# A change to a kernel

A Trainium2 kernel in Tile. Each change is traced through the code before it is run; then its result is given, and at the end why.

## The inputs

From the reference program:

~~~python
D_MODEL = 2048
BATCH = 1
SEQ = 512
DEPTH = 1
CHUNK = 64
HEAD_DIM = 128
N_HEADS_SB = 8
N_HEADS_FOX = 8
W_SB = N_HEADS_SB * HEAD_DIM
W_FOX = N_HEADS_FOX * HEAD_DIM
MIX_WIDTH = W_SB + W_FOX
IN_COLS = 3 * W_SB + 3 * W_FOX + N_HEADS_FOX
D_FF = 4 * D_MODEL
Q_BLOCK = 128
EPS = 1e-6
kernel_name = "hybrid_stickbreaking_fox_block"
_drawn_inputs = setup_inputs
def setup_inputs(seed: int = 0) -> dict:
    key = jax.random.key(seed)
    ks = jax.random.split(key, 12)
    f32 = jnp.float32
    x = jax.random.normal(ks[0], (BATCH, SEQ, D_MODEL), f32)
    g_attn = 1.0 + 0.05 * jax.random.normal(ks[1], (DEPTH, D_MODEL), f32)
    w_in = jax.random.normal(ks[2], (DEPTH, D_MODEL, IN_COLS), f32) * D_MODEL ** -0.5
    b_f = jax.random.uniform(ks[3], (DEPTH, N_HEADS_FOX), f32, 1.0, 4.0)
    g_out_sb = 1.0 + 0.05 * jax.random.normal(ks[4], (DEPTH, W_SB), f32)
    g_out_fox = 1.0 + 0.05 * jax.random.normal(ks[5], (DEPTH, W_FOX), f32)
    w_out = jax.random.normal(ks[6], (DEPTH, MIX_WIDTH, D_MODEL), f32) * MIX_WIDTH ** -0.5
    g_mlp = 1.0 + 0.05 * jax.random.normal(ks[7], (DEPTH, D_MODEL), f32)
    w_up = jax.random.normal(ks[8], (DEPTH, D_MODEL, D_FF), f32) * D_MODEL ** -0.5
    w_down = jax.random.normal(ks[9], (DEPTH, D_FF, D_MODEL), f32) * D_FF ** -0.5
    g_final = 1.0 + 0.05 * jax.random.normal(ks[10], (D_MODEL,), f32)
    return {"x": x, "g_attn": g_attn, "w_in": w_in, "b_f": b_f,
            "g_out_sb": g_out_sb, "g_out_fox": g_out_fox, "w_out": w_out,
            "g_mlp": g_mlp, "w_up": w_up, "w_down": w_down, "g_final": g_final}
def setup_inputs(seed=0):
    import zlib
    import numpy as np
    out = dict(_drawn_inputs(seed))
    spreads = {}
    factors = {}
    for name, (base, spread) in spreads.items():
        noise = np.random.default_rng([zlib.crc32(name.encode()), seed]).standard_normal(out[name].shape)
        drawn = base * np.exp(spread * noise) if base else spread * noise
        out[name] = __import__('jax').numpy.asarray(drawn.astype(out[name].dtype))
    for name, factor in factors.items():
        out[name] = (out[name] * factor).astype(out[name].dtype)
    return out
~~~

## The kernel

This version passes the check below. Parts that the changes do not touch are left out, as marked.

~~~python
from contextlib import ExitStack
import concourse.bass as bass
import concourse.tile as tile
from concourse import mybir
from concourse._compat import with_exitstack
from concourse.masks import make_identity
F32 = mybir.dt.float32
F32R = mybir.dt.float32r
AF = mybir.ActivationFunctionType
ALU = mybir.AluOpType
PSUM = bass.MemoryType.PSUM
P = 128
NT = 512
TB = NT // P
D = 2048
KC = D // P
NH = 8
DFF = 4 * D
EPS = 1e-6
SCALE = P ** -0.5
NEG = -1.0e30
WSB = NH * P
O1 = 6 * WSB
NU = DFF // P // 2
OFF_Q = [896, 1024, 512, 0]
OFF_T = [0, 512, 1024, 896]
@with_exitstack
def block_kernel(ctx, tc, x, g_attn, w_in, b_f, g_out_sb, g_out_fox, w_out, g_mlp, w_up, w_down, g_final, y):
# ... lines 29 to 33 left out
    cp = ctx.enter_context(tc.tile_pool(name="const", bufs=1))
    wp = ctx.enter_context(tc.tile_pool(name="w", bufs=3))
    cp.tile([P, 96], F32, name="pad0")
    pad = ctx.enter_context(tc.tile_pool(name="pad", bufs=1, side="right"))
    pad.tile([P, 120], F32, name="pad2")
    mixp_cm = tc.tile_pool(name="mix", bufs=1, side="right", reuse_waits="tile")
    mixp = mixp_cm.__enter__()
    mixed = mixp.tile([P, 2 * NH, NT], F32, name="mixed")
    up_cm = tc.tile_pool(name="u", bufs=1, side="right", reuse_waits="tile")
    up = up_cm.__enter__()
    dp = ctx.enter_context(tc.tile_pool(name="dp", bufs=1, space=bass.MemoryType.DRAM))
    acc_cms = [tc.tile_pool(name=f"acc{c}", bufs=2, space=PSUM, reuse_waits="tile") for c in "ab"]
    accs = [cm.__enter__() for cm in acc_cms]
    acc_turn = [0]
    class acc:
        @staticmethod
        def tile(*args, **kwargs):
            acc_turn[0] += 1
            return accs[1 - acc_turn[0] % 2].tile(*args, **kwargs)
    lows, last_heads = [None], [None] * 5
    def split(hi, lo, src, scale=None):
        if scale is None:
            ins = act.copy(hi, src)
            lows[0] = dve.tensor_tensor(lo, src, hi.bitcast(F32), op=ALU.subtract)
        else:
            ins = act.mul(hi, src, scale)
            lows[0] = dve.scalar_tensor_tensor(lo, src, scale, hi.bitcast(F32), op0=ALU.mult, op1=ALU.subtract)
        return ins
    more_parts, turn = [], [0]
    def hi_lo(n):
        turn[0] += 1
        i = turn[0] % (3 + len(more_parts))
        if i >= 3:
            return [w[:, :n] for w in more_parts[i - 3]()]
        return [wp.tile([P, 2 * NT], F32R, tag=f"w{c}", name=f"w{c}")[:, :n] for c in "hl"]
    def load_w(src, a, b):
        raw = wp.tile([P, a, b], F32, tag="wraw", name="wraw")
        src = src if isinstance(src, list) else [src]
# ... lines 72 to 81 left out
    def mm3(out, sh, sl, mh, ml, first, last):
        pe.matmul(out, sh, mh, start=first, stop=False, skip_group_check=True)
        pe.matmul(out, sh, ml, start=False, stop=False, skip_group_check=True)
        return pe.matmul(out, sl, mh, start=False, stop=last, skip_group_check=True)
    def rsqrt(out, v, a, b):
        act.activation(a, v, AF.Ln)
        act.activation(a, a, AF.Exp, scale=-0.5)
        dve.scalar_tensor_tensor(b, a, -0.5, v, op0=ALU.mult, op1=ALU.mult)
        dve.tensor_tensor(b, b, a, op=ALU.mult)
        dve.scalar_tensor_tensor(out, b, 1.5, a, op0=ALU.add, op1=ALU.mult)
    def row_rstd(ss, name):
        v = cp.tile([P, TB], F32, name=name + "v")
        dve.tensor_reduce(v, ss, axis=mybir.AxisListType.X, op=ALU.add)
        dve.tensor_scalar(v, v, 1.0 / D, EPS, op0=ALU.mult, op1=ALU.add)
        a = cp.tile([P, TB], F32, name=name + "a")
        b = cp.tile([P, TB], F32, name=name + "b")
        rsqrt(v, v, a, b)
        return v
    def along_free(trp, r, wide):
        for t in range(TB):
            dve.tensor_copy(wide[:, t * P:(t + 1) * P], r[:, t:t + 1].to_broadcast([P, P]))
        ps = trp.tile([P, NT], F32, tag="tr", name="trb")
        for t in range(TB):
            pe.transpose(ps[:, t * P:(t + 1) * P], wide[:, t * P:(t + 1) * P], ident)
        return ps
    def u_tile(c):
        return tuple(up.tile([P, NT], F32R, tag=f"u{p}{c}", name=f"u{p}") for p in "hl")
    ident = cp.tile([P, P], F32, name="ident")
    make_identity(nc, ident)
    g_rows = cp.tile([KC, P], F32, name="g_rows")
    act.dma_start(g_rows, g_attn[0].rearrange("(h p) -> h p", p=P))
    act.preload_act_table_set("natural_log_exp_and_others")
    g_in = cp.tile([P, KC], F32, name="g_in")
    g_rest = cp.tile([P, KC + 2 * NH], F32, name="g_rest")
    g_up, g_sb, g_fx = g_rest[:, :KC], g_rest[:, KC:KC + NH], g_rest[:, KC + NH:]
    bf = cp.tile([P, NH], F32, name="bf")
    cp.tile([P, 16], F32, name="pad1")
    sums = cp.tile([P, TB, 4], F32, name="ss1")
    ss1, last_sum, before_last = sums[:, :, :2], sums[:, 0, 2:3], sums[:, 1, 2:3]
    ss2 = cp.tile([P, TB, 4], F32, name="ss2")
    ss3 = cp.tile([P, TB, 4], F32, name="ss3")
    wsums = dp.tile([P, NH // 2, 4, 2, 2, NT], F32, name="wsums")
    whigh = dp.tile([P, NH // 2, 2, NT], F32, name="whigh")
    wraws = [dp.tile([P, NH // 2, 2, 2, NT], F32, name=f"wraws{p}") for p in (1, 2)]
    A_ORDER = (1, 4, 5, 6, 2, 7, 3)
    ROOMS = [f"f{c}{p}" for c in "hl" for p in A_ORDER]
    EARLY = [ROOMS[i] for i in (0, 1, 2, 3, 12, 13, 6, 7)]
    form1 = ctx.enter_context(tc.tile_pool(name="form1", bufs=1, reuse_waits="tile"))
    with tc.tile_pool(name="att", bufs=1, side="right", reuse_waits="tile") as at:
        utri = at.tile([P, P], F32R, name="utri")
        onesr = at.tile([P, P], F32R, name="onesr")
        h4 = [[form1.tile([P, 4, NT], F32R, tag=EARLY[2 * i + j], name=f"h{c}{i}") for j, c in enumerate("HL")] for i in range(KC // 4)]
        hH, hL = ([h4[k // 4][c][:, k % 4, :] for k in range(KC)] for c in range(2))
        xq = x.rearrange("(t p) c -> p t c", p=P)
        def transpose_x(k, trp):
            c, i = divmod(k, 4)
            ps = trp.tile([P, NT], F32, tag="tr", name="tr")
            for t in range(TB):
                pe.transpose(ps[:, t * P:(t + 1) * P], mixed[:, 4 * c + t, i * P:(i + 1) * P], ident)
            return split(hH[k], hL[k], ps, g_in[:, k:k + 1])
        def accumulate_v(c0, m, steps, prepare=None, more=None, pool_=None):
            per = NT // m
            banks = [(acc if pool_ is None else pool_).tile([P, NT], F32, tag="acc", name="accv")
                     for _ in range(2 if more is not None else TB // per)]
            if more is not None:
                banks += [more.tile([P, NT], F32, tag="more", name="accm") for _ in range(2)]
# ... lines 148 to 161 left out
        def take_v(ps, pairs=1):
            vs = [tuple(at.tile([P, TB, 2 * P], F32R, tag=f"v{c}", name=f"v{c}", bufs=3) for c in "hl") for _ in range(pairs)]
            for t in range(TB):
                for i, (vh, vl) in enumerate(vs):
                    split(vh[:, t, :], vl[:, t, :], ps[t][:, i * 2 * P:(i + 1) * 2 * P], r1[:, t:t + 1])
                    last_heads[2] = lows[0]
            return vs
        def project_q(c0, c, rb):
            ps = acc.tile([P, NT], F32, tag="acc", name="accq")
# ... lines 171 to 176 left out
            f = at.tile([P, NT], F32, tag="uh4", name="qf")
# ... lines 178 to 181 left out
        def wide(name, dt=F32):
            return at.tile([P, 1280], dt, tag=name, name=name)
        def scores(q, k):
            s = atp.tile([P, 1536], F32, tag="s", name="s")
            for i in (3, 2, 0, 1):
                n = (i + 1) * P
                qs = slice(i * P, (i + 1) * P)
                mm3(s[:, OFF_Q[i]:OFF_Q[i] + n], q[0][:, qs], q[1][:, qs], k[0][:, :n], k[1][:, :n], i != 0, True)
            return s[:, :1280]
        def rows(w):
            return [w[:, OFF_Q[i]:OFF_Q[i] + (i + 1) * P] for i in range(TB)]
        def causal(w, op, fill):
            for d, n in ((w[:, P:1280].rearrange("p (a b) -> p a b", b=384)[:, :, 256:], 3), (w[:, 896:1024], 1)):
                pool.affine_select(out=d, in_=d, compare_op=op, fill=fill, base=0,
                                   pattern=[[0, n], [-1, P]] if n > 1 else [[-1, P]], channel_multiplier=1)
        def weigh(h, v, hc, w, gv, left=2):
            pt = atp.tile([P, 1536], F32, tag="s", name="pt")
# ... lines 199 to 205 left out
            if left == 0:
                oq = atp.tile([P, 1536], F32, tag="s", name="oq")
                o, q = oq[:, :NT], oq[:, NT:2 * NT]
            else:
                o, q = atp.tile([P, NT], F32, tag="o", name="o"), None
# ... lines 211 to 214 left out
            if left == 0:
                os_, ra = (at.tile([P, NT], F32, name=f"{c}_last") for c in ("os", "ra"))
            else:
                os_ = at.tile([P, NT], F32, tag="ul4", name="os")
                ra = at.tile([P, NT], F32, tag="uh5", name="ra")
            if left == 1:
                n1 = at.tile([P, 2 * NT], F32, tag="vh", name="n1", bufs=3)
                n2 = at.tile([P, 2 * NT], F32R, tag="vl", name="n2", bufs=3)
# ... lines 223 to 229 left out
            if q is None:
                q = atp.tile([P, NT], F32, tag="o", name="ssq")
# ... lines 232 to 250 left out
        def attend_fox(h, v, hc, q, k):
            ck = atp.tile([P, NT], F32, tag="o", name="ck")
            pe.matmul(ck, nsel[:, h, :], ckT, start=True, stop=True)
            cb = at.tile([P, NT], F32, tag="ul5", name="cb")
# ... lines 255 to 260 left out
            ml = at.tile([P, P], F32, tag="ml", name="ml")
# ... lines 262 to 273 left out
        def v_columns(h):
            return 2 * WSB + h * P if h < NH else o0 + 2 * WSB + (h - NH) * P
        with tc.tile_pool(name="tr0", bufs=2, space=PSUM) as trp:
            def columns(out, v, n):
                ps = trp.tile([P, NT], F32, tag="tr", name="trg")
                pe.transpose(ps[:, :n], v, ident[:n, :n])
                dve.tensor_copy(out, ps[:, :n])
            def column_vectors(out, *rows):
                n = sum(r.shape[0] for r in rows)
                v = at.tile([n, P], F32, tag="rows", name="rows")
                i = 0
                for r in rows:
                    act.dma_start(v[i:i + r.shape[0], :], r)
                    i += r.shape[0]
                columns(out, v, n)
            X_AT = {0: 1, 1: 1, 2: 2, 4: 2, 6: 2, 8: 4, 12: 4}
            xb = mixed.rearrange("p (c t) n -> p c t n", t=TB)
            def prepare(k, step):
                if k in X_AT:
                    c, i = divmod(k, 4)
# ... lines 294 to 310 left out
            psr = along_free(trp, r1, at.tile([P, NT], F32, tag="uh4", name="rw"))
            rb = at.tile([P, NT], F32, name="rb")
            rbq = at.tile([P, NT], F32, name="rbq")
            act.copy(rb, psr)
            act.mul(rbq, psr, SCALE)
            s = at.tile([P, P], F32, tag="uh5", name="tri")
# ... lines 317 to 319 left out
            one = at.tile([P, P], F32, tag="ul5", name="one")
            pool.memset(one, 1.0)
            dve.tensor_copy(onesr, one)
            nsel = at.tile([P, NH, P], F32R, name="nsel")
# ... lines 324 to 329 left out
        with tc.tile_pool(name="attp", bufs=1, space=PSUM, reuse_waits="tile") as atp:
            fl = at.tile([P, TB, NH], F32, name="fl")
            chl = at.tile([P, TB, P], F32, name="chl")
            pool.memset(chl, 0.0)
            cr = at.tile([P, TB, NH], F32R, name="cr")
            cq = at.tile([P, TB, NH], F32, name="cq")
            lf = at.tile([P, TB, 2 * NH], F32R, name="lf")
            fe = at.tile([P, TB, NH], F32, name="fe")
# ... lines 338 to 345 left out
            cps = atp.tile([P, TB, 2 * NH], F32, tag="o", name="cps")
# ... lines 347 to 355 left out
            cT = atp.tile([P, NT], F32, tag="o", name="cT")
            for t in range(TB):
                pe.transpose(cT[:, t * P:(t + 1) * P], chl[:, t, :], ident)
            ckT = at.tile([P, NT], F32R, name="ckT")
            act.copy(ckT, cT)
            def sums_of_weights(m):
                b = mixed[:, :NH].rearrange("p (q a) n -> p q (a n)", a=2)
                sp.dma_start(b.rearrange("p (s j) c -> p s j c", s=2),
                             w_out[2 * m * P:2 * (m + 1) * P].rearrange("(s p) (j c) -> p s j c", s=2, j=2))
                b11, b12, b21, b22 = (b[:, i] for i in range(4))
                for w, raw in zip(wraws, (b11, b21)):
                    both = at.tile([P, 2, NT], F32R, tag="thi", name="tboth")
                    split(both[:, 0], both[:, 1], raw[:, :NT])
                    sp.dma_start(w[:, m // 2, :, m % 2], both.bitcast(F32))
                dve.tensor_tensor(b11, b12, b11, op=ALU.subtract)
                dve.tensor_tensor(b12, b22, b12, op=ALU.subtract)
                dve.tensor_tensor(b22, b22, b11, op=ALU.subtract)
                dve.tensor_tensor(b21, b21, b22, op=ALU.subtract)
                t2 = b22[:, :NT]
                hi = at.tile([P, 2, NT], F32R, tag="thi", name="thi")[:, 0]
                act.copy(hi, t2)
                dve.tensor_tensor(t2.bitcast(F32R), t2, hi.bitcast(F32), op=ALU.subtract)
                sp.dma_start(whigh[:, m // 2, m % 2], hi.bitcast(F32))
                sp.dma_start(wsums[:, m // 2, :, :, m % 2], b.rearrange("p q (d c) -> p q d c", d=2))
            for n in range(0, 2 * NH, 2):
                def project(i):
                    h = order[n + i]
                    e = (o0 if h >= NH else 0) + h % NH * P
                    return project_q(e, 2 * i, rbq), project_q(e + WSB, 2 * i + 1, rb)
                def attend(i, qk):
                    h = order[n + i]
                    with tc.high_priority():
                        (attend_fox if h >= NH else attend_sb)(h % NH, v, i, *qk)
                qk = [project(0), project(1)]
# ... lines 390 to 392 left out
                if n == 2 * NH - 2:
                    ps = accumulate_v([v_columns(order[n])], 2 * P, [4] * 4, pool_=accs[1])
                    with tc.high_priority():
                        vs = take_v(ps)
                elif n % 4 == 2:
                    c = [v_columns(order[n + i]) for i in (0, 2)]
                    vs = take_v(accumulate_v(c[:1] if c[1] == c[0] + 2 * P else c, 4 * P, [2] * 8), 2)
                v = vs.pop(0)
                for i in range(2):
                    attend(i, qk[i])
# ... lines 403 to 405 left out
    form2 = ctx.enter_context(tc.tile_pool(name="form2", bufs=1, reuse_waits="tile"))
    class form:
        @staticmethod
        def tile(*args, tag, **kwargs):
            return (form1 if tag in EARLY else form2).tile(*args, tag=tag, **kwargs)
    G_ORDER = (1, 2, 6, 5, 7, 3, 4)
    G = {p: [form.tile([P, NH, 2 * P], F32R, tag=ROOMS[2 * i + c], name=f"g{p}") for c in range(2)]
         for i, p in enumerate(G_ORDER)}
    F = {p: [None, None] for p in A_ORDER}
    def f_parts(p, a):
        t_ = F[p][a // 2 % 2]
        return [t_[:, a // 4 * 2 + a % 2, c, :] for c in range(2)]
    def f_both(p, a):
        return F[p][a // 2 % 2][:, a // 4 * 2 + a % 2].rearrange("p c n -> p (c n)")
    PAIRS = (0, 1, 4, 5, 6, 7, 2, 3)
    sm = ctx.enter_context(tc.tile_pool(name="sm", bufs=2, reuse_waits="tile"))
    xp_cm = tc.tile_pool(name="xp", bufs=1, reuse_waits="tile")
    xp = xp_cm.__enter__()
    ops, turns = ExitStack(), ExitStack()
    trp = turns.enter_context(tc.tile_pool(name="tr1", bufs=2, space=PSUM, side="right", reuse_waits="tile"))
    xd = [dp.tile([P, TB, NT], F32, name=f"xd{n}") for n in range(4)]
    def a_form(p, c, out, s=None):
        a11, a21, a12, a22 = (c[:, :, i, j:j + 2 * P] for i in range(2) for j in (0, 2 * P))
        s = a22 if s is None else s
        if p == 5:
            dve.tensor_tensor(s, a21, a22, op=ALU.add)
        if p == 6:
            dve.tensor_tensor(s, s, a11, op=ALU.subtract)
        if p == 7:
            dve.tensor_tensor(a21, a11, a21, op=ALU.subtract)
        if p == 3:
            dve.tensor_tensor(a12, a12, s, op=ALU.subtract)
        split(*out, {1: a11, 2: a12, 5: s, 6: s, 4: a22, 7: a21, 3: a12}[p])
    class Unit:
        def __init__(self, u):
            self.u = u
            cols = slice(2 * u * P, 2 * (u + 1) * P)
            rows_ = w_up.rearrange("(a i p) f -> i p a f", i=2, p=P)
            self.rows = rows_[0][:, :, cols], rows_[1][:, :, cols]
            self.b = []
            if u >= 2:
                self.load(0)
                self.load(1)
            self.A = None
            self.both = u >= 2
        def load(self, i, a=slice(0, KC // 2)):
            if a.start == 0:
                self.raw = rw.tile([P, KC // 2, 2 * P], F32, tag="rw", name="wu")
                self.b.append([self.raw[:, :, j * P:(j + 1) * P] for j in range(2)])
            sp.dma_start(self.raw[:, a], self.rows[i][:, a])
        def parts(self, p):
            (b11, b12), (b21, b22) = self.b
            if p == 5:
                dve.tensor_tensor(b11, b12, b11, op=ALU.subtract)
            if p == 6:
                dve.tensor_tensor(b11, b22, b11, op=ALU.subtract)
            if p == 4:
                dve.tensor_tensor(b21, b21, b11, op=ALU.subtract)
            if p == 7:
                dve.tensor_tensor(b12, b22, b12, op=ALU.subtract)
            hi, lo = (w.rearrange("p (a b) -> p a b", b=P) for w in hi_lo(2 * NT))
            split(hi, lo, {1: b11, 2: b21, 5: b11, 6: b11, 4: b21, 7: b12, 3: b22}[p])
            return hi, lo
        def multiply(self, p, parts):
            hi, lo = parts
            if self.A is None:
                self.A, self.C, self.B = (ups.tile([P, NT], F32, tag=c, name=f"ps{c}") for c in "acb")
                self.C, self.rest = self.C[:, :2 * P], self.B[:, 2 * P:]
                if not self.both:
                    self.A, self.B = self.A[:, :2 * P], self.B[:, :2 * P]
            ps = {1: self.A, 6: self.A, 7: self.A, 4: self.A, 2: self.B, 5: self.C, 3: self.C}[p]
            if self.both and p not in (5, 3):
                for a in PAIRS:
                    pe.matmul(ps, hi[:, a, :], f_both(p, a), start=a == PAIRS[0] and p == 1, stop=False, skip_group_check=True)
                    ins = pe.matmul(ps[:, 2 * P:], lo[:, a, :], f_parts(p, a)[0], start=False, stop=a == PAIRS[-1],
                                    skip_group_check=True)
                return ins
            if p == 2:
                pe.matmul(self.rest, hi[:, 0, :], f_parts(p, PAIRS[0])[0], start=True, stop=True, skip_group_check=True)
            for a in PAIRS:
                ins = mm3(ps, hi[:, a, :], lo[:, a, :], *f_parts(p, a), a == PAIRS[0] and p in (1, 5), a == PAIRS[-1])
            return ins
        def product(self, p):
            ins = self.multiply(p, self.parts(p))
            self.finish(p)
            return ins
        def finish_both(self, p):
            if p == 6:
                if self.u % 2 == 0:
                    hidden[0] = sg[0].tile([P, 2, 2, NT], F32, tag="c", name="c", bufs=2)
                self.pair = hidden[0]
                self.c = hidden[0][:, self.u % 2]
                self.m6 = sm.tile([P, 2 * P], F32, tag="m6", name="m6l")
            if p == 2:
                self.l = sg[0].tile([P, 2, NT], F32, tag="l", name="l")
            t1, t2 = slice(0, 2 * P), slice(2 * P, NT)
            if p == 1:
                act.copy(self.B, self.A)
            at_ = {6: (1, t1), 2: (0, t1), 7: (1, t2), 4: (0, t2)}.get(p)
            if at_ is not None:
                ps = self.B if p == 2 else self.A
                act.copy(self.c[:, at_[0], at_[1]], ps[:, :2 * P])
                act.copy(self.m6 if p == 6 else self.l[:, at_[0], at_[1]], ps[:, 2 * P:])
            if p == 7:
                dve.tensor_tensor(self.c[:, 1, t2], self.c[:, 1, t2], self.C, op=ALU.add)
            if p == 3:
                dve.tensor_tensor(self.l[:, 1, t1], self.m6, self.C, op=ALU.add)
            if p == 3:
                dve.tensor_tensor(self.c, self.c, self.l, op=ALU.add)
                act.activation(self.c, self.c, AF.Relu)
                act.activation(self.c, self.c, AF.Square)
        def finish(self, p):
            if self.both:
                return self.finish_both(p)
            if p == 2:
                if self.u % 2 == 0:
                    hidden[0] = rw.tile([P, 2, 2, NT], F32, tag="rw", name="c")
                self.pair = hidden[0]
                self.c = hidden[0][:, self.u % 2]
            t1, t2 = slice(0, 2 * P), slice(2 * P, NT)
            if p in (1, 6, 7):
                self.m = sm.tile([P, 2 * P], F32, tag="m6" if p == 6 else "m", name=f"s{p}", bufs=2 if p == 6 else 1)
                act.copy(self.m, self.A)
                if p == 6:
                    self.m6 = self.m
                if p == 1:
                    self.m1 = self.m
            if p == 7:
                dve.tensor_tensor(self.c[:, 1, t2], self.m, self.C, op=ALU.add)
            if p == 2:
                dve.tensor_tensor(self.c[:, 0, t1], self.m1, self.B, op=ALU.add)
            if p == 4:
                act.copy(self.c[:, 0, t2], self.A)
            if p == 3:
                dve.tensor_tensor(self.c[:, 1, t1], self.m6, self.C, op=ALU.add)
                act.activation(self.c, self.c, AF.Relu)
                act.activation(self.c, self.c, AF.Square)
    aps, bps, cps = (ops.enter_context(tc.tile_pool(name=f"{c}ps", bufs=1, space=PSUM, reuse_waits="tile")) for c in "abc")
    A, B, C = (q.tile([P, 2, NT], F32, name=f"acco{c}") for c, q in zip("abc", (aps, bps, cps)))
    A, B = (A, B), (B, A)
    S_OF = xp.tile([P, NH, 2 * P], F32, tag="hr1", name="s12")
    out_rows = w_out.rearrange("(m s p) c -> s p m c", s=2, p=P)
    def g_form(p, *parts):
        for m0, m1 in parts:
            a_form(p, mixed[:, 2 * m0:2 * m1].rearrange("p (m s) n -> p m s n", s=2), [g[:, m0:m1, :] for g in G[p]])
    def parts_at(pool_, tag):
        t_ = pool_.tile([P, 2, 2 * NT], F32R, tag=tag, name="wx")
        return [t_[:, 0], t_[:, 1]]
    px_cm = tc.tile_pool(name="px", bufs=1, reuse_waits="tile")
    px = px_cm.__enter__()
    def out_piece(p, db, m0):
        hi, lo = (w.rearrange("p (a b) -> p a b", a=2) for w in hi_lo(2 * NT))
        if db == 0 and p in (1, 2):
            begun_ = [sp.dma_start(w.bitcast(F32), wraws[p - 1][:, m0 // 2, i]) for i, w in enumerate((hi, lo))][1]
        elif db == 0 and p == 6:
            begun_ = sp.dma_start(hi.bitcast(F32), whigh[:, m0 // 2])
            sp.dma_start(lo.bitcast(F32), wsums[:, m0 // 2, 3, db])
        else:
            raw = out_weights(p, db, m0)
            casts[0] = split(hi, lo, raw[0])
            begun_ = raw[1]
        ps = {2: B[db], 5: C, 3: C}.get(p, A[db])
        for t in range(2):
            ts = slice(t * P, (t + 1) * P)
            for i in range(2):
                mm3(ps[:, t, :], G[p][0][:, m0 + i, ts], G[p][1][:, m0 + i, ts], hi[:, i, :], lo[:, i, :],
                    m0 + i == 4 and p in (1, 5, 2), m0 + i == 3)
        return begun_
    def out_weights(p, db, m0):
        raw = wp.tile([P, 2, NT], F32, tag="wraw", name="wo")
        cols = slice(db * NT, (db + 1) * NT)
        if p in (1, 2, 3):
            i, j = {1: (0, 0), 2: (1, 0), 3: (1, 1)}[p]
            begun_ = sp.dma_start(raw, out_rows[i][:, m0:m0 + 2, j * 2 * NT:(j + 1) * 2 * NT][:, :, cols])
        else:
            begun_ = sp.dma_start(raw, wsums[:, m0 // 2, {5: 0, 7: 1, 4: 2, 6: 3}[p], db])
        return raw, begun_
    units, casts = [], [None]
    first_loads = [(u, k, slice(a, a + 2)) for u in range(2) for k in range(2) for a in range(0, KC // 2, 2)]
    hr, quarter = [[None, None], [None, None]], {}
    def begin(t, j, db):
        if t + j + db == 0:
            quarter[t, j] = wp.tile([P, 2, NT], F32, tag="wraw", name="x2")
        else:
            quarter[t, j] = xp.tile([P, 2, NT], F32, tag="x2", name="x2", bufs=3)
        sp.dma_start(quarter[t, j], xq[:, 2 * t:2 * t + 2, (2 * j + db) * NT:(2 * j + db + 1) * NT])
    def take(p, db):
        q, ps = {1: ((0, 0), A[db]), 5: ((1, 1), C), 6: ((0, 1), A[db]), 2: ((0, 0), B[db]), 7: ((1, 1), A[db]),
                 3: ((0, 1), C), 4: ((1, 0), A[db])}[p]
        for t in range(2) if p == 4 else [slice(0, 2)]:
            dve.tensor_tensor(quarter[q][:, t, :], quarter[q][:, t, :], ps[:, t, :], op=ALU.add)
    def turn_quarter(t0, j, db):
        n = 2 * j + db
        x_ = quarter[t0, j]
        if hr[db][j] is None:
            hr[db][j] = xp.tile([P, 2, 2, NT], F32, tag=f"hr{j}", name="hr")
        for a in range(2):
            tr = trp.tile([P, 2, 2 * P], F32, tag="tr", name="tr1")
# ... lines 604 to 611 left out
    squares = []
    def take_squares():
        t0, n, x_ = squares.pop(0)
        for t in range(2):
            act.activation(x_[:, t, :], x_[:, t, :], AF.Square, accum_out=ss2[:, 2 * t0 + t, n:n + 1])
    def left_form(p, db, j):
        if F[p][db] is None:
            F[p][db] = form.tile([P, 4, 2, 2 * P], F32R, tag=f"f{'hl'[db]}{p}", name=f"f{p}")
        a_form(p, hr[db][j], [F[p][db][:, 2 * j:2 * j + 2, c, :] for c in range(2)])
    for db in range(2):
        if db == 1:
            begin(0, 0, db)
        else:
# ... lines 625 to 643 left out
            g_form(6, (4, 8), (0, 2), (2, 4))
            last_heads[4] = lows[0]
        for i, p in enumerate(G_ORDER):
            for m0 in (2,) if db == 0 and p in (1, 2) else (4, 6, 0, 2):
                ins = out_piece(p, db, m0)
                if (db or p in (3, 4)) and m0 in (6, 2) and first_loads:
                    with tc.issue_after(ins.ins):
                        u, k, a = first_loads.pop(0)
                        units[u].load(k, a)
                if db == 0 and p in (6, 5, 7) and m0 == 2:
                    with tc.issue_after(ins.ins):
                        begin(*{6: (0, 1), 5: (1, 1), 7: (1, 0)}[p], db)
                if db == 0 and p in (6, 5) and m0 != 4:
                    with tc.issue_after(last_heads[4].ins):
                        g_form({6: 7, 5: 3}[p], {6: (4, 8), 0: (0, 2), 2: (2, 4)}[m0])
            if db == 0 and p == 5:
                more_parts.pop()
                px_cm.__exit__(None, None, None)
                mixp_cm.__exit__(None, None, None)
                rw = ctx.enter_context(tc.tile_pool(name="rw", bufs=5, side="right", reuse_waits="tile"))
                units += [Unit(0), Unit(1)]
            if db == 1 and p == 2:
                begin(0, 1, db)
                begin(1, 1, db)
            if db == 1 and p == 3:
                begin(1, 0, db)
            take(p, db)
            if db == 1:
                for q in A_ORDER[2 * i:2 * i + 2]:
                    for j in range(2):
                        left_form(q, 0, j)
            if len(squares) > 0:
                with ExitStack() as order_:
                    if casts[0] is not None:
                        order_.enter_context(tc.issue_after(casts[0].ins))
                    take_squares()
            if p in (2, 7, 3):
                turn_quarter(*{2: (0, 0), 7: (1, 1), 3: (0, 1)}[p], db)
            if db == 1 and p == 6:
                left_form(1, 1, 0)
            if db == 1 and p == 3:
                left_form(1, 1, 1)
                for j in range(2):
# ... lines 687 to 689 left out
        if db == 1:
            with tc.issue_after(casts[0].ins):
                begun = [units[0].parts(1), units[0].parts(2)]
        else:
            turn_quarter(1, 0, db)
    ops.close()
    ups_cm = tc.tile_pool(name="ups", bufs=2, space=PSUM, reuse_waits="tile")
    ups = ups_cm.__enter__()
    GROUPS = [(0, 3), (3, 3)] + [(u, 4) for u in range(6, NU - 2, 4)]
    ufd, at_unit = {}, {}
    for u0, n in GROUPS:
        ufd[u0, n] = {p: dp.tile([P, 2, n, 2 * P], F32, name=f"ufd{p}_{u0}") for p in range(1, 8)}
        for j in range(n):
            at_unit[u0 + j] = (u0, n), j
    usd = [dp.tile([P, 2, 2, NT], F32, name=f"usd{u}") for u in range(2)]
    def store_form(p, c, u):
        st = wp.tile([P, 2, 2, 2 * P], F32R, tag="wraw", name="st")
        a_form(p, c, (st[:, 0], st[:, 1]))
        (g0, j0), (g1, j1) = (at_unit[u + i] for i in range(2))
        if g0 == g1:
            sp.dma_start(ufd[g0][p][:, :, j0:j0 + 2, :], st.bitcast(F32))
        else:
            for i, (g, j) in enumerate(((g0, j0), (g1, j1))):
                sp.dma_start(ufd[g][p][:, :, j, :], st[:, :, i, :].bitcast(F32))
    def store_last(u, h):
        st = wp.tile([P, 2, NT], F32R, tag="wraw", name="su")
        split(st[:, 0], st[:, 1], hidden[0][:, u, h])
        sp.dma_start(usd[u][:, :, h, :], st.bitcast(F32))
    ORDER = (1, 5, 2, 6, 3, 7, 4)
    UF_AT = dict(zip(ORDER, (1, 5, 6, 2, 7, 4, 3)))
    SUM_AT = dict(zip(ORDER[1:], (1, 5, 6, 2, 7, 4)))
    QUADS = [[2, 3], [4, 7]]
    M, uf = {}, {}
    def x2(t, n):
        return M[QUADS[t // 2][n // 2]][:, t % 2, n % 2, :]
    def load_uf(p, group):
        uf[p] = form.tile([P, 2, group[1], 2 * P], F32R, tag=f"fh{UF_AT[p]}", name=f"uf{p}")
        sp.dma_start(uf[p].bitcast(F32), ufd[group][p])
    def load_b(group, db):
        u0, n = group
        rows_ = w_down[2 * u0 * P:2 * (u0 + n) * P].rearrange("(u s p) c -> s p u c", s=2, p=P)
        b = []
        for s in range(2):
            for j in range(2):
                t_ = rw.tile([P, n, NT], F32, tag="rw", name="wd")
                c0 = j * 2 * NT + db * NT
                sp.dma_start(t_, rows_[s][:, :, c0:c0 + NT])
                b.append(t_)
        return b
    def second(p, b, db, n, first):
        b11, b12, b21, b22 = b
        if p == 5:
            dve.tensor_tensor(b11, b12, b11, op=ALU.subtract)
        if p == 6:
            dve.tensor_tensor(b11, b22, b11, op=ALU.subtract)
        if p == 4:
            dve.tensor_tensor(b21, b21, b11, op=ALU.subtract)
        if p == 7:
            dve.tensor_tensor(b12, b22, b12, op=ALU.subtract)
        src = {1: b11, 2: b21, 5: b11, 6: b11, 4: b21, 7: b12, 3: b22}[p]
        ps = M1[db] if p == 1 else dps.tile([P, 2, NT], F32, tag="dps", name="accd")
        for u0 in range(0, n, 2):
            m = min(2, n - u0)
            hi, lo = (w.rearrange("p (a b) -> p a b", a=m) for w in hi_lo(m * NT))
            split(hi, lo, src[:, u0:u0 + m, :])
            for t in range(2):
                ts = slice(t * P, (t + 1) * P)
                for u in range(m):
                    mm3(ps[:, t, :], uf[p][:, 0, u0 + u, ts], uf[p][:, 1, u0 + u, ts], hi[:, u, :], lo[:, u, :],
                        u0 + u == 0 and (first or p != 1), u0 + u == n - 1)
        if p == 1:
            return
        if first:
            if p not in M:
                M[p] = form.tile([P, 2, 2, NT], F32, tag=f"fl{SUM_AT[p]}", name=f"m{p}")
            act.copy(M[p][:, :, db, :], ps)
        else:
            dve.tensor_tensor(M[p][:, :, db, :], M[p][:, :, db, :], ps, op=ALU.add)
    def add_residual(p, db):
        t0, j = {2: (0, 0), 3: (0, 1), 4: (1, 0), 7: (1, 1)}[p]
        r = wp.tile([P, 2, NT], F32, tag="wraw", name="xr")
        sp.dma_start(r, xd[2 * j + db][:, 2 * t0:2 * t0 + 2, :])
        for t in range(2):
            act.mul(r[:, t], r[:, t], v2[:, 2 * t0 + t:2 * t0 + t + 1])
        dve.tensor_tensor(M[p][:, :, db, :], M[p][:, :, db, :], r, op=ALU.add)
        if p == 7:
            dve.tensor_tensor(M[4][:, :, db, :], M[4][:, :, db, :], r, op=ALU.subtract)
    hidden = {}
    todo, sg = [], []
    old = None
    ins = units[0].multiply(1, begun[0])
    with tc.issue_after(ins.ins):
        turn_quarter(1, 0, 1)
    units[0].multiply(2, begun[1])
    units[0].finish(1)
    units[0].finish(2)
    for p in (1, 2):
        ins = units[1].product(p)
    left_form(4, 1, 0)
    left_form(5, 1, 0)
    for p in (5, 6, 7, 4, 3):
        for j in range(2):
            with tc.issue_after(ins.ins):
                ins = units[j].product(p)
            q = {5: 6, 6: 7, 7: 3}.get(p)
            if q is not None:
                with tc.issue_after(lows[0].ins):
                    if (q, j) != (6, 0):
                        left_form(q, 1, 1 - j)
    while squares:
        take_squares()
    v2 = cp.tile([P, TB], F32, name="v2")
    dve.tensor_reduce(v2, ss2, axis=mybir.AxisListType.X, op=ALU.add)
    dve.tensor_scalar(v2, v2, 1.0 / D, EPS, op0=ALU.mult, op1=ALU.add)
    ev = cp.tile([P, TB], F32, name="ev")
    dve.scalar_tensor_tensor(ev, v2, EPS, v2, op0=ALU.mult, op1=ALU.mult)
    xp_cm.__exit__(None, None, None)
    hx = ctx.enter_context(tc.tile_pool(name="hx", bufs=1, reuse_waits="tile"))
    more_parts.append(lambda: parts_at(hx, "hx"))
    sg_cm = tc.tile_pool(name="sg", bufs=1, reuse_waits="tile")
    sg.append(sg_cm.__enter__())
    turns.close()
    mps_cm = tc.tile_pool(name="mps", bufs=1, space=PSUM, side="right", reuse_waits="tile")
    mps = mps_cm.__enter__()
    M1 = [mps.tile([P, 2, NT], F32, name="m1_0")]
    todo += [(q, hidden[0], 0) for q in A_ORDER]
    for u in range(2, NU + 1):
        new = None if u == NU else Unit(u)
        if u == NU - 1:
            for p in ORDER:
                load_uf(p, GROUPS[0])
            b_first = load_b(GROUPS[0], 0)
        if new is None:
            second(1, b_first, 0, GROUPS[0][1], True)
        for i, (who, p) in enumerate(((new, 1), (old, 4), (new, 5), (old, 3), (new, 6), (new, 2), (new, 7))):
            if who is None:
                continue
            who.product(p)
            if todo and i in (0, 2, 4, 5):
                store_form(*todo.pop(0))
            if p == 3 and who.u % 2 == 1 and who.u < NU - 2:
                todo += [(q, who.pair, who.u - 1) for q in A_ORDER]
        old = new
    ups_cm.__exit__(None, None, None)
    mps2_cm = tc.tile_pool(name="mps2", bufs=1, space=PSUM, side="right", reuse_waits="tile")
    M1.append(mps2_cm.__enter__().tile([P, 2, NT], F32, name="m1_1"))
    dps_cm = tc.tile_pool(name="dps", bufs=2, space=PSUM, reuse_waits="tile")
    dps = dps_cm.__enter__()
    more_parts.append(lambda: parts_at(form, "fl3"))
    turn[0] = 2 + len(more_parts)
    ws, us = {}, [None, None]
    def last_weights(n, at_):
        raw = rw.tile([P, 4, NT], F32, tag="rw", name="wl")
        f = 2 * (NU - 2)
        sp.dma_start(raw, w_down[f * P:(f + 4) * P, n * NT:(n + 1) * NT].rearrange("(a p) c -> p a c", p=P))
        for u in range(2):
            t_ = at_[u]([P, 2, 2, NT], f"ws{n}_{u}")
            ws[n, u] = (t_[:, 0], t_[:, 1])
            split(t_[:, 0], t_[:, 1], raw[:, 2 * u:2 * u + 2, :])
    def in_form(p):
        return lambda shape, name: form.tile(shape, F32R, tag=f"fh{UF_AT[p]}", name=name)
    def last_hidden(u, *tiles):
        us[u] = []
        for i in range(2):
            t_ = tiles[i]([P, 2, NT], f"us{u}_{i}")
            sp.dma_start(t_.bitcast(F32), usd[u][:, :, i, :])
            us[u].append((t_[:, 0], t_[:, 1]))
    jobs = [lambda a=a: store_form(*a) for a in todo] + [lambda u=u, h=h: store_last(u, h) for u in range(2) for h in range(2)]
    pieces = [(p, db) for db in range(2) for p in (2, 3, 7, 4)]
    spare = None
    for g, group in enumerate(GROUPS):
        last = g == len(GROUPS) - 1
        for db in range(2):
            if last and db == 1:
                in_w = lambda shape, name: wp.tile(shape, F32R, tag="wraw", name=name)
                last_hidden(0, in_w, in_w)
                last_weights(0, [lambda shape, name, i=i: spare.tile(shape, F32R, name=name) for i in range(2)])
            b = b_first if g + db == 0 else load_b(group, db)
            for i, p in enumerate(ORDER):
                if g + db + i:
                    second(p, b, db, group[1], g == 0)
                if db == 1 and not last:
                    load_uf(p, GROUPS[g + 1])
                if g == 1 and jobs and i % 2 == 0:
                    jobs.pop(0)()
                if g > 2 and pieces and i == 2:
                    add_residual(*pieces.pop(0))
                if last and db == 1 and p == 6:
                    first_ready = lows[0]
        if g == 1:
            sg_cm.__exit__(None, None, None)
            spare = ctx.enter_context(tc.tile_pool(name="spare", bufs=1, reuse_waits="tile"))
    last_low = lows[0]
    both = form.tile([P, 2, 2, NT], F32R, tag=f"fh{UF_AT[1]}", name="us1")
    last_hidden(1, *(lambda shape, name, i=i: both[:, i] for i in range(2)))
    def closing(db, *sums):
        for o, a, b_ in sums:
            dve.tensor_tensor(*(M1[db] if i == 1 else M[i][:, :, db, :] for i in (o, a, b_)), op=ALU.add)
    def last_product(t, n, pool_, tag):
        ts = slice(t * P, (t + 1) * P)
        ps = pool_.tile([P, NT], F32, tag=tag, name="acce")
        parts = [slice(0, NT)] if (t, n) != (TB - 1, 3) else [slice(0, 2 * P), slice(2 * P, NT)]
        for j, cols in enumerate(parts):
            for i in range(4):
                wh, wl = ws[n, i // 2]
                mm3(ps[:, cols], *(h[:, ts] for h in us[i // 2][i % 2]), wh[:, i % 2, cols], wl[:, i % 2, cols],
                    i == 0 and j == 0, i == 3)
        order_ = ExitStack()
        for j, cols in enumerate(parts):
            x2_ = x2(t, n)[:, cols]
            ins = dve.tensor_tensor(x2_, x2_, ps[:, cols], op=ALU.add)
            junk = spare.tile([P, NT], F32, tag="junk", name="junk3")
# ... lines 902 to 909 left out
    def mean_square(t, tile):
        v, c = tile, 4 if t < TB - 1 else 3
        dve.tensor_reduce(v, ss3[:, t, :c], axis=mybir.AxisListType.X, op=ALU.add)
        dve.tensor_scalar(v, v, 1.0 / D, ev[:, t:t + 1], op0=ALU.mult, op1=ALU.add)
    def last_row(t):
        v, a, b_ = (cp.tile([P, 1], F32, name=f"{c}3{t}") for c in "vab")
# ... lines 916 to 953 left out
    tps = ctx.enter_context(tc.tile_pool(name="tps", bufs=4, space=PSUM, reuse_waits="tile"))
    acc = ctx.enter_context(tc.tile_pool(name="acc2", bufs=4, space=PSUM, reuse_waits="tile"))
    gf = form.tile([P, D], F32, tag="fl3", name="gf")
    sp.dma_start(gf, g_final.unsqueeze(0).to_broadcast([P, D]))
    act.mul(gf, gf, -0.5)
    last_piece = spare.tile([P, NT], F32, name="last")
# ... lines 960 to 974 left out
_INS = ["x", "g_attn", "w_in", "b_f", "g_out_sb", "g_out_fox", "w_out", "g_mlp", "w_up", "w_down", "g_final"]
_OUTS = [((1, 512, 2048), "float32")]
def kernel(**inputs):
# ... lines 978 to 984 left out
    for name in _INS:
        a = _np.ascontiguousarray(inputs[name])
        arrays[f"in_{name}_dram"] = a
        args.append(nc.dram_tensor(f"in_{name}_dram", a.shape, _mybir.dt.from_np(a.dtype), kind="ExternalInput").ap())
    for i, (shape, dtype) in enumerate(_OUTS):
        dt = _mybir.dt.from_np(_np.dtype(dtype))
        args.append(nc.dram_tensor(f"out_{i}_dram", shape, dt, kind="ExternalOutput").ap())
# ... lines 992 to 997 left out
~~~

## The check

Each version is built for the chip and then run in the instruction-level simulator with its race detector on. The run must end, and the outputs must be finite and agree with the reference within bounds. A version can fail by a data race, a semaphore race, a deadlock, NaN or inf, wrong values, a read of memory that it has not written, or a refusal by the build. The simulator fills memory that was never written with NaN and refuses most reads of bytes that still belong to an earlier tile. Tile gives a tile its slot at its first write; tiles of one tag take their slots in the order in which the code first writes them, while other ready work may be reordered; a deadlock over slots is found when the kernel is built. The race detector takes semaphore waits and drains, with what follows from them, as order. Queue order serves between TensorE's matmuls and transposes, except in the row-tile case below; on another engine it does not order a compute instruction's write after an earlier compute instruction's read, whatever the distance. It also counts as data races, when nothing orders them, two engines on one PSUM bank and 32-partition quadrant, reads included; two matmuls from different row tiles of one tiling mode into one bank and quadrant; and two Pool instructions in which different Q7 cores both read or both write the same 16 partitions, the cores being counted from each operand's start partition. A wait on an engine's compute instruction covers its earlier compute instructions. Most reads of SBUF or PSUM bytes last written under another tensor's name are refused, padding included.

## Change 1, to the kernel above

~~~diff
--- before.py
+++ after.py
@@ -424,7 +424,7 @@
     ops, turns = ExitStack(), ExitStack()
     trp = turns.enter_context(tc.tile_pool(name="tr1", bufs=2, space=PSUM, side="right", reuse_waits="tile"))
     xd = [dp.tile([P, TB, NT], F32, name=f"xd{n}") for n in range(4)]
-    def a_form(p, c, out, s=None):
+    def a_source(p, c, s=None):
         a11, a21, a12, a22 = (c[:, :, i, j:j + 2 * P] for i in range(2) for j in (0, 2 * P))
         s = a22 if s is None else s
         if p == 5:
@@ -435,7 +435,9 @@
             dve.tensor_tensor(a21, a11, a21, op=ALU.subtract)
         if p == 3:
             dve.tensor_tensor(a12, a12, s, op=ALU.subtract)
-        split(*out, {1: a11, 2: a12, 5: s, 6: s, 4: a22, 7: a21, 3: a12}[p])
+        return {1: a11, 2: a12, 5: s, 6: s, 4: a22, 7: a21, 3: a12}[p]
+    def a_form(p, c, out, s=None):
+        split(*out, a_source(p, c, s))
     class Unit:
         def __init__(self, u):
             self.u = u
@@ -453,7 +455,7 @@
                 self.raw = rw.tile([P, KC // 2, 2 * P], F32, tag="rw", name="wu")
                 self.b.append([self.raw[:, :, j * P:(j + 1) * P] for j in range(2)])
             sp.dma_start(self.raw[:, a], self.rows[i][:, a])
-        def parts(self, p):
+        def source(self, p):
             (b11, b12), (b21, b22) = self.b
             if p == 5:
                 dve.tensor_tensor(b11, b12, b11, op=ALU.subtract)
@@ -463,8 +465,13 @@
                 dve.tensor_tensor(b21, b21, b11, op=ALU.subtract)
             if p == 7:
                 dve.tensor_tensor(b12, b22, b12, op=ALU.subtract)
-            hi, lo = (w.rearrange("p (a b) -> p a b", b=P) for w in hi_lo(2 * NT))
-            split(hi, lo, {1: b11, 2: b21, 5: b11, 6: b11, 4: b21, 7: b12, 3: b22}[p])
+            return {1: b11, 2: b21, 5: b11, 6: b11, 4: b21, 7: b12, 3: b22}[p]
+        def room(self):
+            return [w.rearrange("p (a b) -> p a b", b=P) for w in hi_lo(2 * NT)]
+        def parts(self, p):
+            src = self.source(p)
+            hi, lo = self.room()
+            split(hi, lo, src)
             return hi, lo
         def multiply(self, p, parts):
             hi, lo = parts
@@ -489,7 +496,7 @@
             ins = self.multiply(p, self.parts(p))
             self.finish(p)
             return ins
-        def finish_both(self, p):
+        def copies(self, p):
             if p == 6:
                 if self.u % 2 == 0:
                     hidden[0] = sg[0].tile([P, 2, 2, NT], F32, tag="c", name="c", bufs=2)
@@ -506,17 +513,25 @@
                 ps = self.B if p == 2 else self.A
                 act.copy(self.c[:, at_[0], at_[1]], ps[:, :2 * P])
                 act.copy(self.m6 if p == 6 else self.l[:, at_[0], at_[1]], ps[:, 2 * P:])
+        def sums(self, p):
+            t1, t2 = slice(0, 2 * P), slice(2 * P, NT)
             if p == 7:
                 dve.tensor_tensor(self.c[:, 1, t2], self.c[:, 1, t2], self.C, op=ALU.add)
             if p == 3:
                 dve.tensor_tensor(self.l[:, 1, t1], self.m6, self.C, op=ALU.add)
-            if p == 3:
                 dve.tensor_tensor(self.c, self.c, self.l, op=ALU.add)
-                act.activation(self.c, self.c, AF.Relu)
-                act.activation(self.c, self.c, AF.Square)
+        def squares(self):
+            act.activation(self.c, self.c, AF.Relu)
+            yield
+            act.activation(self.c, self.c, AF.Square)
         def finish(self, p):
             if self.both:
-                return self.finish_both(p)
+                self.copies(p)
+                self.sums(p)
+                if p == 3:
+                    for _ in self.squares():
+                        pass
+                return
             if p == 2:
                 if self.u % 2 == 0:
                     hidden[0] = rw.tile([P, 2, 2, NT], F32, tag="rw", name="c")
@@ -702,15 +717,22 @@
         for j in range(n):
             at_unit[u0 + j] = (u0, n), j
     usd = [dp.tile([P, 2, 2, NT], F32, name=f"usd{u}") for u in range(2)]
-    def store_form(p, c, u):
+    def form_steps(p, c, u):
+        src = a_source(p, c)
+        yield
         st = wp.tile([P, 2, 2, 2 * P], F32R, tag="wraw", name="st")
-        a_form(p, c, (st[:, 0], st[:, 1]))
+        act.copy(st[:, 0], src)
+        yield
+        dve.tensor_tensor(st[:, 1], src, st[:, 0].bitcast(F32), op=ALU.subtract)
         (g0, j0), (g1, j1) = (at_unit[u + i] for i in range(2))
         if g0 == g1:
             sp.dma_start(ufd[g0][p][:, :, j0:j0 + 2, :], st.bitcast(F32))
         else:
             for i, (g, j) in enumerate(((g0, j0), (g1, j1))):
                 sp.dma_start(ufd[g][p][:, :, j, :], st[:, :, i, :].bitcast(F32))
+    def store_form(p, c, u):
+        for _ in form_steps(p, c, u):
+            pass
     def store_last(u, h):
         st = wp.tile([P, 2, NT], F32R, tag="wraw", name="su")
         split(st[:, 0], st[:, 1], hidden[0][:, u, h])
@@ -813,23 +835,77 @@
     mps = mps_cm.__enter__()
     M1 = [mps.tile([P, 2, NT], F32, name="m1_0")]
     todo += [(q, hidden[0], 0) for q in A_ORDER]
-    for u in range(2, NU + 1):
-        new = None if u == NU else Unit(u)
-        if u == NU - 1:
-            for p in ORDER:
-                load_uf(p, GROUPS[0])
-            b_first = load_b(GROUPS[0], 0)
-        if new is None:
-            second(1, b_first, 0, GROUPS[0][1], True)
-        for i, (who, p) in enumerate(((new, 1), (old, 4), (new, 5), (old, 3), (new, 6), (new, 2), (new, 7))):
-            if who is None:
-                continue
-            who.product(p)
-            if todo and i in (0, 2, 4, 5):
-                store_form(*todo.pop(0))
-            if p == 3 and who.u % 2 == 1 and who.u < NU - 2:
-                todo += [(q, who.pair, who.u - 1) for q in A_ORDER]
-        old = new
+    made = {2: Unit(2)}
+    steps = [(u - i, p, n) for u in range(2, NU)
+             for n, (i, p) in enumerate(((0, 1), (1, 4), (0, 5), (1, 3), (0, 6), (0, 2), (0, 7))) if u - i >= 2]
+    srcs, rooms = {}, {}
+    def at_step(k):
+        return (made[steps[k][0]], steps[k][1]) if 0 <= k < len(steps) else (None, None)
+    def step_source(k):
+        w, p = at_step(k)
+        if w is not None and k not in srcs:
+            srcs[k] = w.source(p)
+    def step_cast(k):
+        w, p = at_step(k)
+        if w is not None:
+            rooms[k] = w.room()
+            act.copy(rooms[k][0], srcs[k])
+    def step_low(k):
+        w, p = at_step(k)
+        if w is not None:
+            hi, lo = rooms[k]
+            lows[0] = dve.tensor_tensor(lo, srcs.pop(k), hi.bitcast(F32), op=ALU.subtract)
+    going, later, pair_next = [], [], None
+    def form_low():
+        if going and going[0][1] == 2:
+            next(going.pop()[0], None)
+        if todo and not going:
+            going.append([form_steps(*todo.pop(0)), 1])
+            next(going[0][0])
+    with tc.manual_schedule(engines={act.engine, dve.engine}):
+        for k in range(-4, len(steps)):
+            n = steps[k][2] if k >= 0 else -1
+            if n == 0 and steps[k][0] + 1 < NU:
+                made[steps[k][0] + 1] = Unit(steps[k][0] + 1)
+            w, p = at_step(k - 1)
+            if w is not None:
+                w.copies(p)
+            step_cast(k + 3)
+            if going and going[0][1] == 1:
+                going[0][1] = 2
+                next(going[0][0])
+            if later and next(later[0], 1):
+                later.pop()
+            step_low(k + 2)
+            if n == 3:
+                step_source(k + 5)
+            step_source(k + 4)
+            if w is not None:
+                w.sums(p)
+                if p == 3:
+                    later.append(w.squares())
+                    if w.u % 2 == 1 and w.u < NU - 2:
+                        pair_next = w
+            if not later and pair_next is not None:
+                todo += [(q, pair_next.pair, pair_next.u - 1) for q in A_ORDER]
+                pair_next = None
+            if n in (1, 3, 6) or n == 5 and steps[k][0] % 2 or k >= 0 and steps[k][0] < 4:
+                form_low()
+            w, p = at_step(k)
+            if w is not None:
+                w.multiply(p, rooms.pop(k))
+    w, p = at_step(len(steps) - 1)
+    w.finish(p)
+    old = w
+    for p in ORDER:
+        load_uf(p, GROUPS[0])
+    b_first = load_b(GROUPS[0], 0)
+    second(1, b_first, 0, GROUPS[0][1], True)
+    for p in (4, 3):
+        old.product(p)
+    if going:
+        for _ in going[0][0]:
+            pass
     ups_cm.__exit__(None, None, None)
     mps2_cm = tc.tile_pool(name="mps2", bufs=1, space=PSUM, side="right", reuse_waits="tile")
     M1.append(mps2_cm.__enter__().tile([P, 2, NT], F32, name="m1_1"))
~~~

### Trace

1. Hunks in order.
- `a_form` becomes `a_source` (in-place DVE sums on `c`) plus `split`.
- `Unit.parts` becomes `source` (in-place sums on the `rw` tiles), `room` (`hi_lo`: tags `wh`/`wl`, `hx`) and the split.
- `finish_both` becomes `copies` (ACT, PSUM to tag `c`, `l`, `m6`), `sums` (DVE) and the generator `squares` (ACT).
- `store_form` becomes the generator `form_steps` (source; cast into `wraw`; low and DMA to `ufd`).
- The loop over units becomes a step pipeline under `tc.manual_schedule` for ACT and DVE. Iteration k does copies(k-1), cast(k+3), low(k+2), source(k+4), sums(k-1), a form, multiply(k). The last unit's 4 and 3 follow after it.

2. Step list. `steps` holds (unit, p, n) and drops entries with `u - i < 2`.
- Unit 2: 0=(2,1), 1=(2,5), 2=(2,6), 3=(2,2), 4=(2,7).
- u=3 is 5..11: 5=(3,1), 6=(2,4), 7=(3,5), 8=(2,3), 9=(3,6), 10=(3,2), 11=(3,7).
- u=4 is 12..18, u=5 is 19..25, u=6 is 26..32, u=7 starts at 33.

Unit 3 is made at k=0, and `at_step(5)` is first read at iteration 1, so no key is missing. Unit u+1 is made at n=0 and first needed at n=3.

3. Rooms. Do four outstanding steps fit? `hx` is appended before the loop, so `turn[0] % 4` gives three `w` sets and one `hx`. At iteration k, rooms k, k+1 and k+2 are live, and cast(k+3) takes the room of k-1. Its multiply was written an iteration earlier and needs nothing from cast(k+3); its low ran at iteration k-3. `rooms.pop(k)` finds its key. This closes.

4. In-place sources in a middle unit: does `source` overwrite a source whose low is still to come? source(j) is at iteration j-4 after `step_low(k + 2)`, which is low(j-2). So low(j-2) has run, but low(j-1) has not. For u>2, p=1 and p=5 are two steps apart, and so are 5 and 6. The adjacent 6, 2, 7 overwrite nothing of the step before: 2 writes nothing and 7 writes `b12`. At n=3, `step_source(k + 5)` is (u,4), writing `b21`, the source of (u,2)=k+2, whose low was just issued. Middle units close.

5. Unit 2 has adjacent steps 0=(2,1) and 1=(2,5).
- Iteration -4: source(0) returns `b11` itself.
- Iteration -3: `act.copy(rooms[0][0], b11)`, then source(1) runs `dve.tensor_tensor(b11, b12, b11, op=ALU.subtract)`.
- Iteration -2: low(0) computes `srcs.pop(0)`, now b12-b11, minus hi(b11).

So hi+lo for product 1 is b12-b11 instead of b11. Steps 1 and 2 repeat this: source(2) at iteration -2 writes `b11 = b22 - b11` before low(1) at iteration -1. These are ordered dependences, so no race is involved, and the values are finite. Unit 2's hidden columns would be grossly wrong. This fault is certain if the run gets that far.

6. `wraw` and forms. Only one form goes at a time. `form_low` completes a stage-2 form before starting the next source, so `a_source`'s in-place sums follow the previous low. The first seven forms start at k=0..6, since `steps[k][0] < 4` there, and the seventh ends at k=7. This closes, and the shapes match `st`.

7. Tag `c`, `bufs=2`, in pool `sg`. Pair (2,3) takes one slot, pair (4,5) the other, and pair (6,7) needs the slot of (2,3) back. When is its last read?
- (3,3) is step 15. Iteration 16 runs its copies and sums and sets `pair_next`; iteration 17 runs Relu; iteration 18 runs Square, `later.pop()`, and adds seven forms to `todo`.
- `form_low` runs at n in (1,3,6), and at n=5 for odd units. Starts: f1 at k=18, f2 at 20, f3 at 22, f4 at 24, f5 at 25, f6 at 27, f7 at 29.
- f7 is cast at iteration 30. k=31 is n=5 with unit 6, even, so `form_low` does not run. Its low, which reads pair (2,3), comes at k=32.

8. When is the new `c` first written? (6,6) is n=4 of u=6, step 30; its `copies` run at iteration 31: `hidden[0] = sg[0].tile(... tag="c", bufs=2)` then `act.copy(self.c[:, ...], ps[:, :2 * P])`. That is an iteration before f7's low. Pair (4,5) cannot free its slot either: (5,3) is step 29 and its forms have not begun.

9. Can DVE reach f7's low while ACT waits? ACT's order in iteration 31 is copies(30), then `step_cast(34)`. DVE's order in iteration 32 is `step_low(34)`, whose `hi` comes from cast(34), then later `form_low` with f7's low. So copies(30) waits for the slot, the slot waits for f7's low, which stands behind low(34) on DVE, low(34) waits for cast(34), and cast(34) stands behind copies(30) on ACT. Both engines are named in `manual_schedule`, so neither order can be swapped if the manual order is the written one. The cycle closes with no outside release, and is found at build.

10. Could the old free scheduling have hidden this? Before, ACT and DVE work could be reordered around a write waiting for its slot; here it cannot. The f7 DMA reads only `st`, so it plays no part.

11. Remaining places.
- `l` (one slot) is last read in the old unit's sums(3) at n=4 and rewritten by copies(2) at n=6, so it is clear.
- `rw` holds five tiles: pair (0,1)'s `c`, plus two each for units 2 and 3. Unit 4's loads wait for unit 2's low(8) at iteration 6, well before cast(12) at iteration 9.
- Operands: PSUM is read by ACT and DVE only, with at most one PSUM input per DVE instruction.
- `sums` at p=7 follows the copies at p=7, in one order.

12. Weighing. Two faults stand. The slot cycle at iterations 31 and 32 is met when the kernel is built, before any value is computed. The overwritten `b11` of unit 2 would give wrong values if the build somehow ordered the instructions otherwise. The forecast is a deadlock over the two slots of tag `c`, with wrong values as the second possibility.

Verdict before the run: it deadlocks (chance of passing: 2 in 100).

### Result

The version deadlocked.

~~~text
DeadlockException: Deadlock detected!
Tile uf1_12996 (needed by I-12997, InstDMACopy from kernel.py::749) is waiting for a slot of tag 'fh1' of pool 'form1' (bufs=1); all of that tag's slots are held by f1_5993.
Tile uf4_13008 (needed by I-13009, InstDMACopy from kernel.py::749) is waiting for a slot of tag 'fh3' of pool 'form1' (bufs=1); all of that tag's slots are held by f3_6282.
Tile uf5_12998 (needed by I-12999, InstDMACopy from kernel.py::749) is waiting for a slot of tag 'fh5' of pool 'form1' (bufs=1); all of that tag's slots are held by f5_6084.
Tile uf6_13002 (needed by I-13003, InstDMACopy from kernel.py::749) is waiting for a slot of tag 'fh2' of pool 'form2' (bufs=1); all of that tag's slots are held by f2_6190.
Tile uf2_13000 (needed by I-13001, InstDMACopy from kernel.py::749) is waiting for a slot of tag 'fh6' of pool 'form1' (bufs=1); all of that tag's slots are held by f6_6091.
Tile c_8011 (needed by I-8013, InstTensorCopy from kernel.py::514) is waiting for a slot of tag 'c' (without tag= or offset=, a tile's tag is its name) of pool 'sg' (bufs=2); all of that tag's slots are held by c_7227, c_7611.
Tile wu_8263 (needed by I-8264, InstDMACopy from kernel.py::457) is waiting for a slot of tag 'rw' of pool 'rw' (bufs=5); all of that tag's slots are held by wu_7663, wu_7864, wu_7866, wu_8063, wu_8065.
Tile uf7_13006 (needed by I-13007, InstDMACopy from kernel.py::749) is waiting for a slot of tag 'fh4' of pool 'form1' (bufs=1); all of that tag's slots are held by f4_5998.
If the tiles on a line above must be live at the same time, raise bufs= for their tag or give some of them another tag.
  line 1068, in kernel: with _tile.TileContext(nc, schedule_with_timeline_sim=True) as tc:
~~~

## Trying a fix

Steps 7 to 9 found it. `c_8011`, needed by I-8013 at line 514, is pair (6,7); `c_7227` and `c_7611` are pairs (2,3) and (4,5). The `wu_8263` and `uf` lines only queue behind it. Step 5's overwritten `b11` also stands and needs its own mend.

~~~diff
--- before.py
+++ after.py
@@ -864,5 +864,13 @@
             next(going[0][0])
     with tc.manual_schedule(engines={act.engine, dve.engine}):
-        for k in range(-4, len(steps)):
+        for k in range(3):
+            step_source(k)
+            step_cast(k)
+            if k < 2:
+                step_low(k)
+        step_source(3)
+        for k in range(len(steps)):
+            if going and going[0][1] == 2:
+                next(going.pop()[0], None)
             n = steps[k][2] if k >= 0 else -1
             if n == 0 and steps[k][0] + 1 < NU:
~~~

The seventh form is cast at iteration 30, and its low now stands at the top of iteration 31, before copies(30) takes the slot; the 14-step period repeats this for later pairs. Unit 2's first sources now each follow the previous low, and iteration 0 finds rooms 0 to 2 and source 3 ready. The rw and room counts still fit. The remaining risk is a fault hidden behind the build failure. Chance of passing: 80 in 100.

The patched version passed the check.

The run confirms that the patched version builds and passes; it was not run on a chip. The finish at the top of each iteration cures the slot cycle, and the prologue cures the overwritten `b11`, though no run tested either alone. The forecast's "each follow the previous low" is false for `step_source(3)`: it precedes `step_low(2)`, harmlessly, since it writes nothing. Given up is some overlap in unit 2's first three steps and between a form's cast and its low.

## Why change 1 failed

A slot is freed only after its old tile's last reader, so that reader must not stand, in the fixed ACT and DVE order, behind work that waits for the new tile's first write. The rule comes from the code and the message. Before the change, the seventh `store_form` of pair (2,3) stood at u=6, i=0, ahead of product 6 at i=4.

The second fault has its own rule: a source changed in place must wait for every cast and low that still reads its old value. `parts` kept this by doing source and split together.

On a chip. The build stops while the instructions are being ordered, so no program exists and nothing reaches a chip.

The trace in hindsight. Steps 7 to 9 decided it, and their counts hold when redone. Step 2's "first needed at n=3" is false for unit 3: its first source comes at iteration 1, which is n=2, still after the unit is made. Step 9's condition, "if the manual order is the written one", is supported by the message. Step 5's second fault is real in the code, though no run reached it, for the build stopped first. The patched version lacks it: source, cast and low of steps 0 and 1 are each complete before the next source. The verdict leaned on no left-out line.

To carry over. When a loop is turned into a pipeline with a fixed order on two engines, count for each rotating tag the iteration of the old tile's last read against that of the new tile's first write. A last read written later, behind work that waits on the stalled engine, is a deadlock over slots. Count the prologue too, where steps that a full loop keeps apart can be adjacent.
